# Transformer block with differential and latent attention, gating and routed experts

A Trainium2 kernel in Tile, and a series of changes to it. Each change is traced through the code, then its result is given.

The kernel runs 256 tokens as two tiles of 128 through projections, attention branches, gating and an expert layer. Weight slabs are loaded into numbered SBUF slots and split into `hi` and `lo` F32R parts on ScalarE and VectorE, and each contraction step issues three matmuls per output into a bank of PSUM. The eight banks are divided between accumulators, drawn by `acc_bank()`, and auxiliary uses, drawn by `bank()`, each with one buffer per tag. Generators registered with `b.stream` and queued loads are interleaved with the matmul units through `beat`. Tile orders conflicting reads and writes of a tile and holds a new tile back until the earlier tile of its slot is released.

## The inputs

The reference program's inputs, by name, type and shape:

~~~text
x: float32 [1, 256, 1024]
p: float32 [1, 1, 256, 256]
positions: int32 [1, 256]
w_in: float32 [1, 1024, 9216]
a_ln_g: float32 [1, 1024]
a_ln_b: float32 [1, 1024]
a_w_s: float32 [1, 8, 128, 128]
a_b_s: float32 [1, 8, 128]
b_lam_q1: float32 [1, 64]
b_lam_k1: float32 [1, 64]
b_lam_q2: float32 [1, 64]
b_lam_k2: float32 [1, 64]
b_subln_g: float32 [1, 128]
w_branch_a: float32 [1, 1024, 1024]
w_branch_b: float32 [1, 1024, 1024]
w_out: float32 [1, 1024, 1024]
w_ple: float32 [1, 256, 1024]
w_ple_gate: float32 [1, 1024, 1024]
ln_g: float32 [1, 1024]
ln_b: float32 [1, 1024]
c_2: float32 [1, 1024]
positions_2: int32 [1, 256]
w_mod_2: float32 [1, 1024, 6144]
b_mod_2: float32 [1, 6144]
g_mix_norm_2: float32 [1, 1024]
w_in_2: float32 [1, 1024, 4008]
b_forget_2: float32 [1, 8]
g_q_lat_2: float32 [1, 256]
w_q_up_2: float32 [1, 256, 768]
g_kv_lat_2: float32 [1, 128]
w_kv_up_2: float32 [1, 128, 1024]
w_o_mla_2: float32 [1, 512, 1024]
w_o_fox_2: float32 [1, 512, 1024]
w_out_2: float32 [1, 1024, 1024]
g_ffn_norm_2: float32 [1, 1024]
w_router_2: float32 [1, 1024, 64]
b_router_2: float32 [1, 64]
w_exp_gate_2: float32 [1, 64, 1024, 256]
w_exp_up_2: float32 [1, 64, 1024, 256]
w_exp_down_2: float32 [1, 64, 256, 1024]
w_sh_gate_2: float32 [1, 1024, 256]
w_sh_up_2: float32 [1, 1024, 256]
w_sh_down_2: float32 [1, 256, 1024]
g_final_2: float32 [1024]
~~~

## The kernel

This version passes the check below. Parts that the changes do not touch are left out, as marked.

~~~python
import math
from collections import deque
from contextlib import ExitStack
import numpy as np
import concourse.bass as bass
import concourse.tile as tile
from concourse import mybir
from concourse._compat import with_exitstack
F32 = mybir.dt.float32
F32R = mybir.dt.float32r
BF16 = mybir.dt.bfloat16
I32 = mybir.dt.int32
AF = mybir.ActivationFunctionType
OP = mybir.AluOpType
AX = mybir.AxisListType
PSUM = bass.MemoryType.PSUM
P = 128
D = 1024
KT = 8
NEG = -1.0e30
ALPHA = 2.0 ** 0.25
LAM_INIT = 0.8 - 0.6
NSLOT = 22
FINE = 6
NE = 64
FIXED = 6
HEAVY = 32
GROUPS = "HHLHHLHHLHHL"
SH_AT = 6
FAR = 4096.0
def dram(ap, offset, dims):
    return bass.AP(tensor=ap.tensor, offset=ap.offset + offset, ap=dims)
MOD_AT = {12, 13, 15, 17, 20, 22, 25, 27, 30, 31, 34, 37, 40, 42, 45, 47, 49, 64, 66, 68, 70, 72, 74, 76}
class Lazy:
    def __init__(self, b, *what):
        self.b, self.what, self.t, self.pending = b, what, None, False
    def get(self):
        assert not self.pending, self.what
        if self.t is None:
            self.t = self.b.slot(*self.what)
        return self.t
    def __getitem__(self, key):
        return self.get()[key]
class Slab:
    def __init__(self, pieces, kts, cols, uses):
        self.pieces, self.kts, self.cols, self.uses = pieces, kts, cols, uses
        self.raw = self.hi = self.lo = None
        self.split = 0
class Builder:
    def __init__(self, ctx, tc):
        self.tc, self.nc = tc, tc.nc
        self.slot_pool = ctx.enter_context(tc.tile_pool(name="slots", bufs=1))
        self.keep = ctx.enter_context(tc.tile_pool(name="keep", bufs=1))
        self.work_ctx = ctx.enter_context(ExitStack())
        self.early = self.work_ctx.enter_context(tc.tile_pool(name="early", bufs=1))
        self.work = self.work_ctx.enter_context(tc.tile_pool(name="work", bufs=2))
        self.psum = ctx.enter_context(tc.tile_pool(name="psum", bufs=1, space=PSUM))
        self.acc_banks, self.aux_banks = deque([0, 1, 2]), deque([3, 4, 5, 6, 7])
        self.free_slots = deque(range(NSLOT))
        self.held = {}
        self.uid = 0
        self.loads = deque()
        self.reserve = 0
        self.late_reserve = 3
        self.waiting, self.max_waiting = 0, 5
        self.pieces = deque()
        self.pairs = 0
        self.max_pairs = 3
        self.streams = []
        self.n_slabs = 0
        self.fixed = None
        self.smalls = deque()
        self.extras, self.hold, self.quiet, self.beats = deque(), False, False, 0
        self.extra = deque()
        self.ordered = False
    def name(self, s):
        self.uid += 1
        return f"{s}_{self.uid}"
    def slot(self, shape, dtype, name):
        n = self.free_slots.popleft()
        pool = self.slot_pool if n < NSLOT else self.work
        t = pool.tile(shape, dtype, tag=f"slot{n}", name=self.name(name), bufs=1)
        self.held[id(t)] = (n, t)
        return t
    def lazy(self, shape, dtype, name):
        return Lazy(self, shape, dtype, name)
    def free(self, *tiles):
        for t in tiles:
            t = t.get() if isinstance(t, Lazy) else t
            n, _ = self.held.pop(id(t))
            self.free_slots.append(n)
    def const(self, shape, dtype, name):
        return self.keep.tile(shape, dtype, tag=name, name=name)
    def dense(self, shape, dtype, name):
        return self.early.tile(shape, dtype, tag=name, name=name)
    def tmp(self, shape, dtype, tag):
        size = 1
        for n in shape[1:]:
            size *= n
        kind, bufs = ("tiny", 12) if size <= 16 else ("small", 6) if size <= 64 else ("medium", 3) if size <= 128 else ("large", 4) if size <= 512 else ("huge", 2)
        if self.fixed:
            kind, bufs = tag, self.fixed.get(tag, 2)
        return self.work.tile(shape, dtype, tag=kind, name=self.name(tag), bufs=bufs)
    def next_work(self, fixed, more):
        self.work_ctx.close()
        self.fixed = fixed
        self.free_slots.extend(range(NSLOT, NSLOT + more))
        self.work = self.work_ctx.enter_context(self.tc.tile_pool(name="work2", bufs=2, reuse_waits="tile"))
    def _bank(self, n):
        return self.psum.tile([P, 512], F32, tag=f"bank{n}", name=self.name(f"bank{n}"))
    def bank(self):
        self.aux_banks.rotate(-1)
        return self._bank(self.aux_banks[-1])
    def acc_bank(self):
        self.acc_banks.rotate(-1)
        return self._bank(self.acc_banks[-1])
# ... lines 117 to 130 left out
    def add_slab(self, slab):
        first = self.n_slabs < FINE
        between = self.between if self.n_slabs == 0 else {}
        def load():
            slab.raw = self.slot([P, slab.kts, slab.cols], F32, "raw")
            slab.at = self.beats
            self.waiting += 1
            for src, c0, c1 in slab.pieces:
                if first:
                    for k in range(slab.kts):
                        self.nc.sync.dma_start(slab.raw[:, k, c0:c1], src[:, k])
                        if k in between:
                            between[k]()
                else:
                    self.nc.sync.dma_start(slab.raw[:, :, c0:c1], src)
        self.loads.append((load, False))
        for k in range(slab.kts):
# ... lines 148 to 154 left out
    def piece(self, force=False):
        slab, k = self.pieces[0]
        nc = self.nc
        if slab.raw is None or not force and self.beats - slab.at < 4:
            return False
        if k == 0:
            if self.pairs >= self.max_pairs or len(self.free_slots) < 2:
                return False
            self.pairs += 1
            if slab.kts * slab.cols <= D:
                slab.tiles = [self.slot([P, 2, slab.kts, slab.cols], F32R, "hi_lo")]
                slab.hi, slab.lo = slab.tiles[0][:, 0], slab.tiles[0][:, 1]
            else:
                slab.tiles = [self.slot([P, slab.kts, slab.cols], F32R, n) for n in ("hi", "lo")]
                slab.hi, slab.lo = slab.tiles
        nc.scalar.copy(slab.hi[:, k], slab.raw[:, k])
        nc.vector.tensor_tensor(slab.lo[:, k], slab.raw[:, k], slab.hi[:, k].bitcast(F32), op=OP.subtract)
        slab.split = k + 1
        if slab.split == slab.kts:
            self.free(slab.raw)
            self.waiting -= 1
        self.pieces.popleft()
        return True
    def need(self, slab):
        while slab.split < slab.kts:
            self.pump()
            while not self.piece(True):
                assert self.pairs < self.max_pairs and self.free_slots and self.loads, f"no room to split a weight slab: {self.pairs} {len(self.free_slots)} {[t.name for _, t in self.held.values()]}"
                self.pump(force=True)
    def unit(self, slab, t, act, k0, kt_all, outs, done=None, lo_last=False):
        nc = self.nc
        self.need(slab)
        steps = [(k, o, a, w) for k in range(slab.kts) for o in range(len(outs)) for a, w in ((0, slab.hi), (0, slab.lo), (1, slab.hi))]
        if lo_last == "w":
            steps.sort(key=lambda step: step[3] is slab.lo)
        elif lo_last:
            steps.sort(key=lambda step: step[2])
        left = [3 * slab.kts] * len(outs)
        for i, (k, o, a, w) in enumerate(steps):
            ps, c0, n = outs[o]
            left[o] -= 1
            stop = k0 + slab.kts == kt_all and left[o] == 0
            if t is None:
                nc.tensor.matmul(ps, w[:, k, c0:c0 + n], act[a][:, k0 + k], start=(k0 == 0 and i == 0), stop=stop, skip_group_check=True)
            else:
                nc.tensor.matmul(ps, act[a][:, k0 + k, t * P:(t + 1) * P], w[:, k, c0:c0 + n],
                                 start=(k0 == 0 and left[o] == 3 * slab.kts - 1), stop=stop)
            if (i + 1) % (3 * len(outs)) == 0:
                if done and i + 1 == len(steps):
                    done()
                self.beat()
        slab.uses -= 1
        if slab.uses == 0:
            self.free(*slab.tiles)
            self.pairs -= 1
    def beat(self):
# ... lines 211 to 226 left out
        else:
            self.extras.popleft()
    def banks(self, n_acc):
        self.acc_banks, self.aux_banks = deque(range(n_acc)), deque(range(n_acc, 8))
    def stream(self, gen, wait=0):
        self.streams.append([gen, wait])
        return gen
    def run_extra(self):
        step, j = self.extras[0]
        while not step(j, True):
            self.pump(force=True)
        self.extras.popleft()
    def finish(self, gen):
        self.streams = [s for s in self.streams if s[0] is not gen]
        for _ in gen:
            pass
# ... lines 243 to 250 left out
    def rsqrt(self, out, in_, mul, eps):
        nc = self.nc
        t = self.tmp(list(out.shape), F32, f"rs{out.shape[1]}")
        nc.vector.tensor_scalar(t, in_, mul, eps, op0=OP.mult, op1=OP.add)
        nc.gpsimd.tensor_tensor(out, t, self.neg_half[:, :out.shape[1]], op=OP.pow)
    def split_T(self, src, t, hi, lo, kts, k_base=0, k_src=0, contiguous=False, scale=None):
        nc = self.nc
        for k in range(0, kts, 4):
            n = min(4, kts - k)
            ps = self.bank()
            for j in range(n):
                f = k_src + k + j
                c = src[:, f::kts] if contiguous else src[:, f * P:(f + 1) * P]
                nc.tensor.transpose(ps[:, j * P:(j + 1) * P], c, self.ident)
            v = ps[:, :n * P].rearrange("p (k n) -> p k n", k=n)
            h = hi[:, k_base + k:k_base + k + n, t * P:(t + 1) * P]
            l = lo[:, k_base + k:k_base + k + n, t * P:(t + 1) * P]
            if scale is None:
                nc.scalar.copy(h, v)
                nc.vector.tensor_tensor(l, v, h.bitcast(F32), op=OP.subtract)
            else:
                nc.scalar.activation(h, v, AF.Copy, scale=scale)
                nc.vector.scalar_tensor_tensor(l, v, scale, h.bitcast(F32), op0=OP.mult, op1=OP.subtract)
            yield
    def scaled_T(self, src, t, hi, lo, kts, scale, shift=None):
        nc = self.nc
        for k in range(0, kts, 4):
# ... lines 278 to 299 left out
def tile_block(ctx: ExitStack, tc: tile.TileContext, a: dict, out: bass.AP, taps=None):
# ... lines 301 to 304 left out
    def tap(name, view):
        if name in taps:
            nc.sync.dma_start(taps[name], view.get() if isinstance(view, Lazy) else view)
# ... lines 308 to 321 left out
    def load_x(t, c, n=1):
        cc = slice(c * 512, (c + n) * 512)
        nc.sync.dma_start(x_sb[:, t, cc], x_in[:, t, cc])
# ... lines 325 to 327 left out
    def warm_up(n):
        for _ in range(n):
            nc.tensor.matmul(warm[:, :P], ones, ident, start=True, stop=True, skip_group_check=True)
# ... lines 331 to 333 left out
    gate_f = b.const([P, D], F32, "gate_f")
    def room(lo, hi, tile=gate_f, **dims):
        v = tile[:, lo:hi]
        return v.rearrange(f"p ({' '.join(dims)} x) -> p {' '.join(dims)} x", **dims) if dims else v
    smalls = []
    def small(shape, dtype, name, *srcs, slow=False, keep=False, at=None):
# ... lines 340 to 343 left out
        return t
    def by_feature(name, lo, n):
        return a[name][0, lo:lo + n].rearrange("(p k) -> p k", p=P)
    pos_i = small([P, 2], I32, "pos_i", a["positions"][0].rearrange("(t p) -> p t", p=P), slow=True)
# ... lines 348 to 364 left out
    def tables(pos, fr, cosv, sinv):
        w = fr.shape[1]
        pos_f = b.tmp([P, 2], F32, "pos_f")
        nc.vector.tensor_copy(pos_f, pos)
        ang, turns, s_h, c_h, mag = (b.tmp([P, 2, w], F32, n) for n in ("ang", "turns", "s_h", "c_h", "mag"))
        for t in range(2):
            nc.vector.tensor_scalar(ang[:, t], fr, pos_f[:, t:t + 1], None, op0=OP.mult)
        big = 1.5 * 2.0 ** 23
        nc.vector.tensor_scalar(turns, ang, 1.0 / (2 * math.pi), big, op0=OP.mult, op1=OP.add)
        nc.vector.tensor_scalar(turns, turns, -big, None, op0=OP.add)
        c1 = 6.28125
        c2 = 2029.0 / 2.0 ** 20
        for c in (c1, c2, 2 * math.pi - c1 - c2):
            nc.vector.scalar_tensor_tensor(ang, turns, -c, ang, op0=OP.mult, op1=OP.add)
        nc.vector.scalar_tensor_tensor(mag, ang, -1.0, ang, op0=OP.mult, op1=OP.max)
        nc.scalar.activation(s_h, ang, AF.Sin, scale=0.5)
        nc.scalar.activation(c_h, mag, AF.Sin, bias=half_pi, scale=-0.5)
        nc.vector.tensor_tensor(mag, s_h, c_h, op=OP.mult)
        nc.vector.tensor_scalar(sinv[:, :, w:], mag, 2.0, None, op0=OP.mult)
        nc.vector.tensor_scalar(sinv[:, :, :w], mag, -2.0, None, op0=OP.mult)
        nc.vector.tensor_tensor(mag, s_h, s_h, op=OP.mult)
        nc.vector.tensor_scalar(cosv[:, :, :w], mag, -2.0, 1.0, op0=OP.mult, op1=OP.add)
        nc.vector.tensor_copy(cosv[:, :, w:], cosv[:, :, :w])
# ... lines 388 to 390 left out
    def plan_slab(key, pieces, kts, cols, uses=2):
        slab = Slab(pieces, kts, cols, uses)
        plan.setdefault(key, []).append(slab)
        b.add_slab(slab)
# ... lines 395 to 397 left out
        def load():
            t.pending = False
            for dst, src in parts:
                nc.sync.dma_start(dst(t.get()), src)
        b.loads.append((load, late))
        return t
    def plan_rows(name, srcs):
        return plan_load([P, 2, D], name, [(lambda t, i=i: t[:, i], dram(src, off, [[0, P], [1, D]])) for i, (src, off) in enumerate(srcs)])
    def rows(w, kt_all, contiguous):
        return w.rearrange("(p k) n -> p k n" if contiguous else "(k p) n -> p k n", p=P)
# ... lines 408 to 417 left out
    mod_dram = ctx.enter_context(tc.tile_pool(name="mod_dram", bufs=1, space=bass.MemoryType.DRAM))
    def mod_finish(blk):
        acc = mod_acc[blk]
        yield 6
        ps = b.bank()
        for j in range(4):
            nc.tensor.matmul(ps[32 * j:32 * j + 32], ones[:, :32], acc[:, j * 512:(j + 1) * 512], start=True, stop=True)
        rows = acc[:, :512]
        nc.scalar.copy(rows, ps)
        line = mod_dram.tile([4, 512], F32, name=f"mod_line_{blk}", tag=f"mod_line_{blk}")
        nc.scalar.dma_start(line, rows[0::32])
        yield 8
        flat = line.rearrange("a n -> (a n)")
        for half in range(2):
            part = 2 * blk + half
            v = flat[half * D:(half + 1) * D]
            if part in (2, 5):
                all_g = acc[:, D:2 * D]
                nc.scalar.dma_start(all_g, dram(v, 0, [[0, P], [1, D]]))
            else:
                col = acc[:, 512 + KT * half:512 + KT * (half + 1)]
                nc.scalar.dma_start(col, v.rearrange("(p k) -> p k", p=P))
        yield 8
        for half in range(2):
            part = 2 * blk + half
            if part in (2, 5):
                g = gate_m if part == 2 else gate_f
                nc.vector.tensor_tensor(g, all_g, g, op=OP.add)
            else:
                m = mod_col[:, {0: 0, 1: 1, 3: 2, 4: 3}[part]]
                nc.vector.tensor_tensor(m, acc[:, 512 + KT * half:512 + KT * (half + 1)], m, op=OP.add)
        b.free(acc)
        yield
    mod_streams = []
    def mod_ready(blk):
        while len(mod_streams) <= blk:
            b.run_extra()
        for m in mod_streams[:blk + 1]:
            b.finish(m)
    def mod_slab(blk, k):
        box = {}
        def load():
            box["raw"] = b.slot([P, 2 * D], F32, "wm")
            box["at"] = b.beats
            b.waiting += 1
            nc.sync.dma_start(box["raw"], w_mod[:, k, blk * 2 * D:(blk + 1) * 2 * D])
        def step(j, force=False):
            if "raw" not in box or not force and b.beats - box["at"] < 10:
                return False
            if k == 0 and j == 0:
# ... lines 468 to 470 left out
            d = mod_acc[blk][:, j * 512:(j + 1) * 512]
            r = box["raw"][:, j * 512:(j + 1) * 512]
            if k == 0:
                nc.vector.tensor_scalar(d, r, c_col[:, 0:1], None, op0=OP.mult)
            else:
                nc.vector.scalar_tensor_tensor(d, r, c_col[:, k:k + 1], d, op0=OP.mult, op1=OP.add)
            if j == 3:
                b.free(box["raw"])
                b.waiting -= 1
                if k == KT - 1:
                    mod_streams.append(b.stream(mod_finish(blk)))
            return True
        def add():
            b.loads.append((load, False))
            for j in range(4):
                b.extras.append((step, j))
# ... lines 487 to 490 left out
    cs = {}
    for key, c0 in (("q", 3072), ("k", 4096), ("v", 5120), ("za", 2048), ("zb", 6144), ("ga", 7168), ("gb", 8192), ("va", 1024), ("ua", 0)):
        cs[key, 0], cs[key, 1] = c0, c0 + 512
        if key == "k":
# ... lines 495 to 572 left out
    class Gemm:
# ... lines 574 to 578 left out
        def unit(self, i, t, lo_last=False):
            if self.ps[t] is None:
                self.ps[t] = b.acc_bank()
            ps = self.ps[t][:, :self.cols]
            last = i == len(self.slabs) - 1
            outs = [(ps, 0, self.cols)]
            if self.by_feature:
                outs = [(ps[:, 2 * P * j:2 * P * (j + 1)], P * (2 * t + j), P) for j in range(2)]
            b.unit(self.slabs[i], None if self.by_feature else t, self.act, 4 * i, self.kt_all, outs, (lambda: self.post(t, ps)) if last else None, lo_last)
        def run(self, tiles=(0, 1), lo_last=False):
            for i in range(len(self.slabs)):
                for t in tiles:
                    self.unit(i, t, lo_last if i == 0 else False)
    def slot_r(name, kts=KT):
        return b.lazy([P, kts, 2 * P], F32R, name)
    xT = (slot_r("xTh"), slot_r("xTl"))
    q_sb = b.lazy([P, 2, D], F32, "q")
    k_sb = b.lazy([P, 2, D], F32, "k")
    def rope_post(dst, c):
        def post(t, ps):
            v = ps.rearrange("p (h d) -> p h d", d=64)
            m1 = b.tmp([P, 8, 64], F32, "m1")
            m2 = b.tmp([P, 8, 64], F32, "m2")
            nc.vector.tensor_tensor(m1, v, cos_t[:, t, None, :].to_broadcast([P, 8, 64]), op=OP.mult)
            nc.vector.tensor_tensor(m2[:, :, :32], v[:, :, 32:], sin_t[:, t, None, :32].to_broadcast([P, 8, 32]), op=OP.mult)
            nc.vector.tensor_tensor(m2[:, :, 32:], v[:, :, :32], sin_t[:, t, None, 32:].to_broadcast([P, 8, 32]), op=OP.mult)
            nc.vector.tensor_tensor(dst[:, t, c * 512:(c + 1) * 512].rearrange("p (h d) -> p h d", d=64), m1, m2, op=OP.add)
        return post
    def features(tile, c, j):
        return tile[:, 1024 * c + 512 * j:1024 * c + 512 * (j + 1)]
    def raw_post(dst, c):
        def post(j, ps):
            nc.scalar.copy(features(dst, c, j), ps)
        return post
    def copy_post(dst, c):
        def post(t, ps):
            nc.scalar.copy(dst[:, t, c * 512:(c + 1) * 512], ps)
        return post
    gq = [Gemm(("q", c), 512, KT, xT, rope_post(q_sb, c)) for c in range(2)]
    gk = [Gemm(("k", c), 512, KT, xT, rope_post(k_sb, c)) for c in range(2)]
    b.reserve = 2
    b.pump()
    for _ in b.split_T(x_sb[:, 0], 0, *xT, 4):
        pass
    warm_up(3)
    def rest_of_x():
        yield from b.split_T(x_sb[:, 1], 1, *xT, 4)
        yield 1
        yield from b.split_T(x_sb[:, 0], 0, *xT, 4, 4, 4)
        yield 1
        yield from b.split_T(x_sb[:, 1], 1, *xT, 4, 4, 4)
    b.stream(rest_of_x(), 1)
    def early():
        tables(pos_i, freq, cos_t, sin_t)
        yield 14
        c_sig = b.tmp([P, KT], F32, "c_sig")
        nc.scalar.activation(c_sig, c_col, AF.Sigmoid)
        nc.gpsimd.tensor_tensor(c_col, c_col, c_sig, op=OP.mult)
        yield 25
        tables(pos_i2, freq[:, 0:32:2], cos_2, sin_2)
    b.stream(early(), 10)
    wsT = gate_m.rearrange("p (g n) -> p g n", g=8)
    def prep_ws():
        ws_m = b.slot([P, 8, P], F32, "ws_m")
        nc.gpsimd.affine_select(ws_m, ws_raw.get(), pattern=[[0, 8], [-1, P]], compare_op=OP.is_ge, fill=0.0, base=0, channel_multiplier=1)
        b.free(ws_raw)
        yield 10
        for j in range(2):
            ps = b.bank()
            for g in range(4):
                nc.tensor.transpose(ps[:, g * P:(g + 1) * P], ws_m[:, 4 * j + g], ident)
            nc.scalar.copy(wsT[:, 4 * j:4 * j + 4], ps.rearrange("p (g s) -> p g s", g=4))
            yield
# ... lines 652 to 655 left out
    def prep_p():
        for t in range(2):
            yield from b.split_T(p_sb[:, t], t, *pT, 2)
        b.free(p_sb)
    neg_lam = b.dense([P, 1], F32, "neg_lam")
    def prep_lam():
# ... lines 662 to 665 left out
        nc.scalar.activation(sm, sm, AF.Exp)
        nc.vector.tensor_tensor(neg_lam, sm[:, 1:2], sm[:, 0:1], op=OP.subtract)
        nc.vector.tensor_scalar(neg_lam, neg_lam, -LAM_INIT, None, op0=OP.add)
        yield
    s_lam = b.stream(prep_lam(), 20)
# ... lines 671 to 674 left out
    for i, g in enumerate(gq + gk):
        if i == 2:
            b.stream(prep_ws())
        if i == 3:
            b.stream(prep_p())
        g.run(lo_last="w" if i == 0 else False)
    qT = b.lazy([P, 8, 2 * P], F32, "qT")
    kT = b.lazy([P, 8, 2 * P], F32, "kT")
    def head_T(src, dst, scale):
        for t in range(2):
            for j in range(2):
# ... lines 686 to 692 left out
    def prep_qk():
        yield from head_T(q_sb, qT, 0.125)
        yield from head_T(k_sb, kT, 1.0)
# ... lines 696 to 738 left out
    def diff_out(h):
        aT, rec = dh.pop(h)
        ps = b.bank()
        vh = gv_sb[:, :, h * P:(h + 1) * P]
        nc.tensor.matmul(ps[:, :P], aT[:, :P], vh[:, 0], start=True, stop=True)
        nc.tensor.matmul(ps[:, P:2 * P], aT[:, P:2 * P], vh[:, 0], start=True, stop=False)
        nc.tensor.matmul(ps[:, P:2 * P], aT[:, 2 * P:], vh[:, 1], start=False, stop=True)
        for t in range(2):
            oh = o_sb[:, t, h * P:(h + 1) * P]
            nc.vector.tensor_scalar(oh, ps[:, t * P:(t + 1) * P], rec[:, t, 0:1], None, op0=OP.mult)
            junk = b.tmp([P, P], F32, "junk")
            nc.scalar.activation(junk, oh, AF.Square, accum_out=ssq[:, t, h:h + 1])
    def attention1():
        yield from b.skewed(range(8), (diff_scores, diff_T, diff_out), 3)
        b.free(qT, kT, gv_sb)
    s_att = b.stream(attention1())
    zb = b.lazy([P, 2, D], F32, "zb")
    gzb = [Gemm(("zb", c), 512, KT, xT, copy_post(zb, c)) for c in range(2)]
    for g in gza:
        g.run()
    def sig_post(dst, c):
        def post(t, ps):
            nc.scalar.activation(dst[:, t, c * 512:(c + 1) * 512], ps, AF.Sigmoid)
        return post
    def gate_post(dst, c):
        def post(j, ps):
            nc.scalar.activation(features(dst, c, j), ps, AF.Sigmoid)
        return post
    sga = b.lazy([P, 2 * D], F32, "sga")
    sgb = b.lazy([P, 2 * D], F32, "sgb")
    ggb = [Gemm(("gb", c), 512, KT, xT, gate_post(sgb, c), True) for c in range(2)]
    gga = [Gemm(("ga", c), 512, KT, xT, gate_post(sga, c), True) for c in range(2)]
    for g in gzb:
        g.run()
    def silu(z):
        for t in range(2):
            for j in range(2):
                s = b.tmp([P, 512], F32, "sg")
                zc = features(z, t, j) if z is za else z[:, t, j * 512:(j + 1) * 512]
                nc.scalar.activation(s, zc, AF.Sigmoid)
                nc.vector.tensor_tensor(zc, zc, s, op=OP.mult)
                yield 6
    for g in gga:
        g.run()
    b.finish(s_att)
    s_zb = b.stream(silu(zb))
    ggb[0].run()
    b.finish(s_zb)
    s_za = b.stream(silu(za))
    rs_o = b.dense([P, 2, 8], F32, "rs_o")
    ybT = (slot_r("ybTh"), slot_r("ybTl"))
    def gate_b():
        rf = rs_o.rearrange("p t h -> p (t h)")
        b.rsqrt(rf, ssq.rearrange("p t h -> p (t h)"), 1.0 / P, 1e-5)
        nc.gpsimd.tensor_scalar(sub_g, sub_g, 1.0 - LAM_INIT, None, op0=OP.mult)
        yield 5
        for t in range(2):
            ov = o_sb[:, t].rearrange("p (h d) -> p h d", d=P)
            nc.vector.tensor_tensor(ov, ov, rs_o[:, t, :, None].to_broadcast([P, 8, P]), op=OP.mult)
            yield
            nc.vector.tensor_tensor(o_sb[:, t], o_sb[:, t], zb[:, t], op=OP.mult)
            yield
        for t in range(2):
            yield 2
            yield from b.split_T(o_sb[:, t], t, *ybT, KT, scale=sub_g)
        tap("yb", o_sb)
        b.free(o_sb, zb)
    s_gb = b.stream(gate_b())
    va = b.lazy([P, 2, D], F32, "va")
    va_st = b.dense([P, 2, 2, 6], F32, "va_st")
    def va_post(c):
        def post(t, ps):
            d = va[:, t, c * 512:(c + 1) * 512]
            nc.scalar.activation(d, ps, AF.Gelu)
            nc.vector.bn_stats(va_st[:, t, c], d)
        return post
    gva = [Gemm(("va", c), 512, KT, xT, va_post(c)) for c in range(2)]
    ggb[1].run()
    b.finish(s_za)
    ua = b.lazy([P, 2 * D], F32, "ua")
    def ua_post(c):
        def post(j, ps):
            d = features(ua, c, j)
            nc.scalar.activation(d, ps, AF.Gelu)
            nc.vector.tensor_tensor(d, d, features(za, c, j), op=OP.mult)
        return post
    gua = [Gemm(("ua", c), 512, KT, xT, ua_post(c), True) for c in range(2)]
    for g in gva:
        g.run()
    def layer_norm(t, src, st, gain, bias_ap, out_ap, eps):
        mv = b.tmp([P, 2], F32, "mv")
# ... lines 830 to 833 left out
        for c in range(2):
            cc = slice(c * 512, (c + 1) * 512)
            nc.vector.scalar_tensor_tensor(src[:, cc], src[:, cc], mv[:, 0:1], gain[:, cc], op0=OP.subtract, op1=OP.mult)
            nc.vector.scalar_tensor_tensor(out_ap[:, cc], src[:, cc], rs, bias_ap[:, cc], op0=OP.mult, op1=OP.add)
        yield 2
    def ln_va():
        for t in range(2):
            yield from layer_norm(t, va[:, t], va_st[:, t], lnp[:, 0], lnp[:, 1], va[:, t], 1e-5)
        b.free(lnp)
    s_lnva = b.stream(ln_va())
    def split_into(dst, c, j, val):
        f = slice(4 * c + 2 * j, 4 * c + 2 * j + 2)
        v = val.rearrange("p (k n) -> p k n", k=2)
        nc.scalar.copy(dst[0][:, f], v)
        nc.vector.tensor_tensor(dst[1][:, f], v, dst[0][:, f].bitcast(F32), op=OP.subtract)
    def branch_b_post(c):
        def post(j, ps):
            d = features(sgb, c, j)
            nc.vector.tensor_tensor(d, ps, d, op=OP.mult)
        return post
# ... lines 854 to 859 left out
    def gating():
        for j in range(4):
# ... lines 862 to 868 left out
            nc.vector.tensor_tensor(m.rearrange("p (g t n) -> p g t n", g=2, t=2), ps.rearrange("p (g t n) -> p g t n", g=2, t=2),
                                    bs[:, 2 * j:2 * j + 2, None, :].to_broadcast([P, 2, 2, P]), op=OP.add)
            nc.vector.tensor_tensor(d, m, d, op=OP.mult)
            split_into(yaT, j // 2, j % 2, d)
# ... lines 873 to 884 left out
    for g in gbb:
        g.run()
    b.finish(s_ya)
    b.free(*ybT)
    for dst, m in ((gate_m, 2), (gate_f, 5)):
        nc.sync.dma_start(dst, dram(a["b_mod_2"], m * D, [[0, P], [1, D]]))
    base = b.lazy([P, 2, D], F32, "base")
    gpg = [Gemm(("pg", c), 512, KT, xT, sig_post(base, c)) for c in range(2)]
    gba[0].run()
    gba[1].run()
    b.free(*yaT)
    def ple_post(c):
        def post(t, ps):
            d = base[:, t, c * 512:(c + 1) * 512]
            nc.vector.tensor_tensor(d, ps, d, op=OP.mult)
            nc.vector.scalar_tensor_tensor(d, x_sb[:, t, c * 512:(c + 1) * 512], ALPHA, d, op0=OP.mult, op1=OP.add)
        return post
    x1_st = b.dense([P, 2, 2, 6], F32, "x1_st")
    def mix_post(c):
        def post(t, ps):
            d = base[:, t, c * 512:(c + 1) * 512]
            nc.vector.tensor_tensor(d, ps, d, op=OP.add)
            nc.vector.bn_stats(x1_st[:, t, c], d)
        return post
    gmx = [Gemm(("mx", c), 512, KT, mT, mix_post(c)) for c in range(2)]
    for g in gpg:
        g.run()
    b.free(*xT)
    b.free(sga, sgb)
    gpl = [Gemm(("pl", c), 512, 2, pT, ple_post(c)) for c in range(2)]
    b.banks(5)
    for g in gpl:
        g.unit(0, 0)
    x1 = base
    hT = (slot_r("hTh"), slot_r("hTl"))
    scale_m = b.dense([P, KT], F32, "scale_m")
    mod_ready(0)
    nc.vector.scalar_tensor_tensor(scale_m, mod_col[:, 1], 1.0, g_mix, op0=OP.add, op1=OP.mult)
    def rms_scale(t, src, dst):
        ss = b.tmp([P, 2], F32, "ss")
        for c in range(2):
            cc = slice(c * 512, (c + 1) * 512)
            nc.scalar.activation(dst[:, cc], src[:, cc], AF.Square, accum_out=ss[:, c:c + 1])
        rs = b.tmp([P, 1], F32, "rms_rs")
        nc.vector.tensor_tensor(rs, ss[:, 0:1], ss[:, 1:2], op=OP.add)
        b.rsqrt(rs, rs, 1.0 / D, 1e-6)
        nc.vector.tensor_scalar(dst, src, rs, None, op0=OP.mult)
    xn = b.lazy([P, 2, D], F32, "xn")
    def enter2(t):
        yield from layer_norm(t, x1[:, t], x1_st[:, t], lnx[:, 0], lnx[:, 1], x1[:, t], 1e-5)
        rms_scale(t, x1[:, t], xn[:, t])
        yield (4, 8)[t]
        b.quiet = True
        yield 1
        yield from b.scaled_T(xn[:, t], t, *hT, KT, scale_m, mod_col[:, 0])
        b.quiet = False
    b.max_pairs = 6
# ... lines 942 to 950 left out
    b.free(*mT)
    b.banks(3)
    b.finish(s_e0)
    s_e1 = b.stream(enter2(1))
# ... lines 955 to 960 left out
    def lat_post(t, ps):
        nc.scalar.copy(lat[:, t], ps)
    def head_post(dst):
        def post(t, ps):
            nc.scalar.copy(dst[:, t, :, 0:64], ps.rearrange("p (h d) -> p h d", d=64))
        return post
    def fv_post(t, ps):
        nc.scalar.copy(vv[:, 1, t], ps)
# ... lines 969 to 993 left out
    def latents():
# ... lines 995 to 1002 left out
        nc.vector.tensor_scalar(tm[:, 1], ss[:, 1], 1.0 / 128, 1e-6, op0=OP.mult, op1=OP.add)
        nc.gpsimd.tensor_tensor(rs, tm.rearrange("p a t -> p (a t)"), b.neg_half[:, :4], op=OP.pow)
        yield 4
        for t in range(2):
            nc.vector.tensor_scalar(lat[:, t, :256], lat[:, t, :256], rs[:, t:t + 1], None, op0=OP.mult)
            nc.vector.tensor_scalar(lat[:, t, 256:384], lat[:, t, 256:384], rs[:, 2 + t:3 + t], None, op0=OP.mult)
        for t in range(2):
            kp = b.tmp([P, 1, 32], F32, "kpe")
            rope_small(kp, lat[:, t, None, 384:416], t, 1)
            nc.gpsimd.tensor_copy(k_mla[:, t, :, 64:96], kp.to_broadcast([P, 8, 32]))
        yield 3
        for t in range(2):
            yield from b.scaled_T(lat[:, t, :256], t, latT[:, 0, 0:2], latT[:, 1, 0:2], 2, g_ql)
            yield from b.scaled_T(lat[:, t, 256:384], t, latT[:, 0, 2:3], latT[:, 1, 2:3], 1, g_kvl)
    def forget():
        z = b.tmp([P, 2, 8], F32, "z")
# ... lines 1019 to 1027 left out
        yield 6
        ps = b.bank()
        nc.tensor.matmul(ps[:, 0:8], upper, logf[:, 0], start=True, stop=True)
        nc.tensor.matmul(ps[:, 8:16], upper, logf[:, 1], start=True, stop=False)
        nc.tensor.matmul(ps[:, 8:16], ones, logf[:, 0], start=False, stop=True)
        for t in range(2):
            v = ps[:, 8 * t:8 * t + 8]
            nc.vector.tensor_scalar(fq[:, t, :, 64], v, 8.0, None, op0=OP.mult)
            nc.vector.tensor_scalar(fk[:, t, :, 65], v, -8.0, None, op0=OP.mult)
        yield
    def lat_chain():
        yield from latents()
        yield from forget()
    s_lat = b.stream(lat_chain())
    g_fq.run((1,))
    b.max_pairs = 4
    g_fk.run((1,))
    b.finish(s_lat)
    def q_up_post(t, half, ps):
        v = ps.rearrange("p (h d) -> p h d", d=96)
        d = q_mla[:, t, 4 * half:4 * half + 4]
        nc.scalar.copy(d[:, :, :64], v[:, :, :64])
        rope_small(d[:, :, 64:], v[:, :, 64:], t, 4)
    def kv_up_post(t, half, ps):
        v = ps.rearrange("p (h d) -> p h d", d=128)
        nc.scalar.copy(k_mla[:, t, 4 * half:4 * half + 4, :64], v[:, :, :64])
        nc.vector.tensor_copy(vv[:, 0, t, 256 * half:256 * half + 256].rearrange("p (h d) -> p h d", d=64), v[:, :, 64:])
    oT = {}
    def o_T(which):
        if which not in oT:
            oT[which] = b.slot([P, 2, 4, 2 * P], F32R, which)
        return oT[which][:, 0], oT[which][:, 1]
    def heads_T(src, width, dst, scale):
        for t in range(2):
            for j in range(2):
                ps = b.bank()
                for h in range(4):
                    nc.tensor.transpose(ps[:width, h * P:(h + 1) * P], src[:, t, 4 * j + h], ident)
                nc.scalar.mul(dst[:width, 4 * j:4 * j + 4, t * P:(t + 1) * P], ps[:width].rearrange("p (h n) -> p h n", h=4), scale)
                yield 1
    def soft_heads(qT, kT, width, v, which):
        st = {}
        def scores(h):
            sc = b.bank()
            for t in range(2):
                nc.tensor.matmul(sc[:, P * t:P * (2 * t + 1)], qT[:width, h, P * t:P * (t + 1)], kT[:width, h, :P * (t + 1)],
# ... lines 1074 to 1088 left out
        def transposed(h):
            pr = st[h]
            ps = b.bank()
            for j in range(3):
                nc.tensor.transpose(ps[:, j * P:(j + 1) * P], pr[:, j * P:(j + 1) * P], ident)
            st[h] = b.tmp([P, 384], F32, "aT2")
            nc.vector.tensor_copy(st[h], ps[:, :384])
        def weighted(h):
            if h % 2 == 0:
                return
            ps = b.bank()
            for t in range(2):
                for e in range(2):
                    nc.tensor.matmul(ps[64 * e:64 * e + 64, P * t:2 * P], v[:, t, (h - 1 + e) * 64:(h + e) * 64],
                                     st[h - 1 + e][:, 2 * P * t:2 * P + P * t], start=(t == 0), stop=(t == 1), skip_group_check=True)
            hi, lo = (p[:, h // 2] for p in o_T(which))
            nc.scalar.copy(hi, ps[:, :2 * P])
            nc.vector.tensor_tensor(lo, ps[:, :2 * P], hi.bitcast(F32), op=OP.subtract)
        return b.skewed(range(8), (scores, transposed, weighted), 1)
    def attention2(q_src, k_src, width, v, scale, which):
        qT = b.lazy([P, 8, 2 * P], F32, "qT2")
        kT = b.lazy([P, 8, 2 * P], F32, "kT2")
        yield from heads_T(q_src, width, qT, scale)
        b.free(lat_fq if which == "of" else q_src)
        yield from heads_T(k_src, width, kT, 1.0)
        b.free(k_src)
        yield from soft_heads(qT, kT, width, v, which)
        b.free(qT, kT)
    ready = []
    def attention_all():
        yield from attention2(fq, fk, 66, vv[:, 1], 0.125, "of")
        assert ready
        yield from attention2(q_mla, k_mla, 96, vv[:, 0], 1.0 / math.sqrt(96.0), "om")
    s_at = b.stream(attention_all())
    g_fv.run()
    Ga = b.lazy([P, 2 * D], F32, "Ga")
    Gb = b.lazy([P, 2 * D], F32, "Gb")
    g_gates = [Gemm((key, c), 512, KT, hT, raw_post(dst, c), True) for key, dst in (("Gb", Gb), ("Ga", Ga)) for c in range(2)]
    for i, (key, k0, cols, kts, post) in enumerate((("qup", 0, 384, 2, q_up_post), ("kvup", 2, 512, 1, kv_up_post))):
        act = (latT[:, 0, k0:k0 + kts], latT[:, 1, k0:k0 + kts])
        for t in range(2):
            pss = [b.bank() for _ in range(2)]
            b.unit(plan[key][0], t, act, 0, kts, [(pss[c][:, :cols], cols * c, cols) for c in range(2)])
            for c in range(2):
                post(t, c, pss[c][:, :cols])
            g_gates[0].unit(i, t)
    b.free(latT)
    ready.append(True)
    b.max_pairs = 3
    for g in g_gates[1:]:
        g.run()
    b.free(*hT)
    def gates2(g):
        for t in range(2):
            h = g[:, t * D:(t + 1) * D]
            nc.scalar.activation(h, h, AF.Sigmoid)
    def of_post(c):
        def post(j, ps):
            d = features(Gb, c, j)
            nc.vector.tensor_tensor(d, ps, d, op=OP.mult)
        return post
    def om_post(c):
        def post(j, ps):
            d = features(Ga, c, j)
            nc.vector.tensor_tensor(d, ps, d, op=OP.mult)
            nc.vector.tensor_tensor(d, d, features(Gb, c, j), op=OP.add)
            split_into(m2T, c, j, d)
        return post
    m2T = (slot_r("m2Th"), slot_r("m2Tl"))
    gates2(Gb)
    for c in range(2):
        Gemm(("of", c), 512, 4, o_T("of"), of_post(c), True).run()
    b.free(oT["of"])
    b.finish(s_at)
    b.free(vv)
    gates2(Ga)
    Gemm(("om", 0), 512, 4, o_T("om"), om_post(0), True).run()
    Gemm(("om", 1), 512, 4, o_T("om"), om_post(1), True).run()
    b.free(oT["om"])
    b.late_reserve = 1
    b.free(Ga, Gb)
    mod_ready(2)
    x2 = x1
    def mix2_post(c):
        def post(t, ps):
            d = x2[:, t, c * 512:(c + 1) * 512]
            s = b.tmp([P, 512], F32, "gm")
            nc.vector.tensor_tensor(s, ps, gate_m[:, c * 512:(c + 1) * 512], op=OP.mult)
            nc.vector.tensor_tensor(d, s, d, op=OP.add)
        return post
# ... lines 1179 to 1189 left out
    def h2_T(t):
        for k in range(0, KT, 4):
            ps = b.bank()
            for j in range(4):
                nc.tensor.transpose(ps[:, j * P:(j + 1) * P], xh[:, t, k + j::KT], ident)
            for j in range(4):
# ... lines 1196 to 1199 left out
                else:
                    nc.scalar.activation(o, i, AF.Identity, scale=sc, bias=bi)
    def router(t):
        ps = b.bank()
        for k in range(KT):
            nc.tensor.matmul(ps[:, :64], h2[:, k, t * P:(t + 1) * P], w_r[:, k], start=(k == 0), stop=(k == KT - 1))
        nc.scalar.activation(score[:, t], ps[:, :64], AF.Sigmoid)
# ... lines 1207 to 1213 left out
    def shared_gate(t, ps):
        g = sh[t]
        nc.scalar.activation(g, ps[:, :256], AF.Sigmoid)
        nc.vector.tensor_tensor(g, ps[:, :256], g, op=OP.mult)
        nc.vector.tensor_tensor(g, ps[:, 256:], g, op=OP.mult)
# ... lines 1219 to 1235 left out
    FILL, DONE = -3.0e38, -2.0e38
# ... lines 1237 to 1278 left out
    def split_xh(t):
        x_t = xh[:, t].rearrange("p (f k) -> p f k", k=KT)
        hi, lo = (v[:, t].rearrange("p k f -> p f k") for v in (xh_hi, xh_lo))
        nc.scalar.copy(hi, x_t)
        nc.gpsimd.tensor_tensor(lo, x_t, hi.bitcast(F32), op=OP.subtract)
# ... lines 1284 to 1368 left out
    def seed():
        for t in range(2):
            for c in range(2):
                nc.vector.tensor_copy(moe[t][c], x2[:, t, c * 512:(c + 1) * 512])
        b.free(x2)
# ... lines 1374 to 1396 left out
    NS = len(steps)
# ... lines 1398 to 1485 left out
    def spread(c):
        cc = slice(c * 512, (c + 1) * 512)
        ps = b._bank(2)
        nc.tensor.matmul(ps, ones[0:1], fin[0:1, 0, cc], start=True, stop=True)
        nc.scalar.copy(fin[:, 1, cc], ps)
# ... lines 1491 to 1533 left out
    def measure(t, c):
        nc.scalar.activation(junk, moe[t][c], AF.Square, accum_out=ss[:, t, c:c + 1])
    def gained(t, c):
        cc = slice(c * 512, (c + 1) * 512)
        nc.vector.tensor_tensor(res[:, t, cc], moe[t][c], fin[:, 1, cc], op=OP.mult)
# ... lines 1539 to 1612 left out
_OUTS = [((1, 256, 1024), "float32")]
def kernel(**inputs):
# ... lines 1615 to 1618 left out
    for name, value in inputs.items():
        arr = np.ascontiguousarray(value)
        arrays[f"in_{name}_dram"] = arr
        aps[name] = nc.dram_tensor(f"in_{name}_dram", arr.shape, mybir.dt.from_np(arr.dtype), kind="ExternalInput").ap()
    out = nc.dram_tensor("out_0_dram", _OUTS[0][0], F32, kind="ExternalOutput").ap()
# ... lines 1624 to 1628 left out
~~~

## The check

Each version is built for the chip and then run in the instruction-level simulator with its race detector on. The run must end, and the outputs must be finite and agree with the reference within bounds. A version can fail by a data race (a PSUM bank conflict among them), a semaphore race, a deadlock, NaN or inf, wrong values, a read of memory that it has not written, or a refusal by the build. The simulator fills memory that was never written with NaN and refuses most reads of bytes that still belong to an earlier tile. Tile gives a tile its slot at its first write; tiles of one tag take their slots in the order in which the code first writes them, while other ready work may be reordered; a deadlock over slots is found when the kernel is built.

## Change 1, to the kernel above

~~~diff
--- before.py
+++ after.py
@@ -441,11 +441,21 @@
         for half in range(2):
             part = 2 * blk + half
             if part in (2, 5):
-                g = gate_m if part == 2 else gate_f
-                nc.vector.tensor_tensor(g, all_g, g, op=OP.add)
+                for c in range(2):
+                    ps = b.bank()
+                    nc.tensor.matmul(ps, ones, acc[:, half * D + c * 512:half * D + (c + 1) * 512], start=True, stop=True)
+                    g = (gate_m if part == 2 else gate_f)[:, c * 512:(c + 1) * 512]
+                    nc.vector.tensor_tensor(g, ps, g, op=OP.add)
+                    yield
             else:
+                ps = b.bank()
+                v = acc[:, half * D:(half + 1) * D].rearrange("p (f k) -> p k f", k=KT)
+                for k in range(KT):
+                    nc.tensor.matmul(ps[:, k:k + 1], v[:, k], ones[:, 0:1], start=True, stop=True)
+                    if k % 4 == 3:
+                        yield
                 m = mod_col[:, {0: 0, 1: 1, 3: 2, 4: 3}[part]]
-                nc.vector.tensor_tensor(m, acc[:, 512 + KT * half:512 + KT * (half + 1)], m, op=OP.add)
+                nc.vector.tensor_tensor(m, ps[:, :KT], m, op=OP.add)
         b.free(acc)
         yield
     mod_streams = []
@@ -602,7 +612,7 @@
             nc.vector.tensor_tensor(m1, v, cos_t[:, t, None, :].to_broadcast([P, 8, 64]), op=OP.mult)
             nc.vector.tensor_tensor(m2[:, :, :32], v[:, :, 32:], sin_t[:, t, None, :32].to_broadcast([P, 8, 32]), op=OP.mult)
             nc.vector.tensor_tensor(m2[:, :, 32:], v[:, :, :32], sin_t[:, t, None, 32:].to_broadcast([P, 8, 32]), op=OP.mult)
-            nc.vector.tensor_tensor(dst[:, t, c * 512:(c + 1) * 512].rearrange("p (h d) -> p h d", d=64), m1, m2, op=OP.add)
+            nc.gpsimd.tensor_tensor(dst[:, t, c * 512:(c + 1) * 512].rearrange("p (h d) -> p h d", d=64), m1, m2, op=OP.add)
         return post
     def features(tile, c, j):
         return tile[:, 1024 * c + 512 * j:1024 * c + 512 * (j + 1)]
~~~

The modulation finish now sums `acc` over partitions with `ones` matmuls and adds from PSUM into `gate_m`, `gate_f` and `mod_col`, and the final rope add moves to `nc.gpsimd`. Two things are to be checked: whether `acc` still holds the unreduced per-partition products wherever the new matmuls read it, and whether each `ps` from `b.bank()` stays its owner's across the yields until its add.

`mod_finish` first reduces each 512-column chunk `j` of `acc` into `ps[32 * j:32 * j + 32]`. `nc.scalar.copy(rows, ps)` writes that result over `acc[:, :512]`, so partitions 32j to 32j+31 now hold the finished sum Sj. The DMAs then write `col` into columns 512 to 527, or `all_g` over `acc[:, D:2 * D]` for parts 2 and 5. These lines stay, and the new matmuls are traced after them on the same tile, so Tile orders them to read the later contents.

For part 0, the columns below 512 therefore sum to 32·(S0+S1+S2+S3) instead of S0. For part 5, columns 1024 to 2047 hold the finished gate in all 128 partitions, and `ones` returns 128 times it into `gate_f`. Part 3 reads the same region after part 2 was broadcast there.

Each `ps` is its own tile, and a later request for its bank waits for a release that depends on every accessor, the add included. The banks hold; `mod_col` and `gate_f` receive wrong sums.

Verdict: it gives wrong values.

Result: the version gave wrong values.

~~~text
output 0 (1, 256, 1024): relative error 1.416e+00 (under 2e-2 is asked for); farthest at (0, 39, 663): -55.87828826904297 for 55.757179260253906
~~~

## Change 2, to the kernel above

~~~diff
--- before.py
+++ after.py
@@ -790,8 +790,11 @@
     def gate_b():
         rf = rs_o.rearrange("p t h -> p (t h)")
         b.rsqrt(rf, ssq.rearrange("p t h -> p (t h)"), 1.0 / P, 1e-5)
-        nc.gpsimd.tensor_scalar(sub_g, sub_g, 1.0 - LAM_INIT, None, op0=OP.mult)
-        yield 5
+        for t in range(2):
+            zv = zb[:, t].rearrange("p (h d) -> p h d", d=P)
+            nc.gpsimd.tensor_tensor(zv, zv, sub_g[:, None, :].to_broadcast([P, 8, P]), op=OP.mult)
+            yield 2
+        nc.vector.tensor_scalar(rf, rf, 1.0 - LAM_INIT, None, op0=OP.mult)
         for t in range(2):
             ov = o_sb[:, t].rearrange("p (h d) -> p h d", d=P)
             nc.vector.tensor_tensor(ov, ov, rs_o[:, t, :, None].to_broadcast([P, 8, P]), op=OP.mult)
@@ -800,7 +803,7 @@
             yield
         for t in range(2):
             yield 2
-            yield from b.split_T(o_sb[:, t], t, *ybT, KT, scale=sub_g)
+            yield from b.split_T(o_sb[:, t], t, *ybT, KT)
         tap("yb", o_sb)
         b.free(o_sb, zb)
     s_gb = b.stream(gate_b())
~~~

The gain `sub_g` is now multiplied into `zb` on `nc.gpsimd` instead of scaling `split_T`, and `1.0 - LAM_INIT` is applied to `rs_o`. Two things are to be checked: whether the factor `1.0 - LAM_INIT` enters `o_sb` exactly once through `rs_o`, and whether `sub_g` holds, in every partition, the per-feature gains along the free axis that the broadcast against `zv` takes.

`rf` is a view of `rs_o`. `b.rsqrt` fills it, and the new `nc.vector.tensor_scalar` multiplies it by `1.0 - LAM_INIT`, which is 0.8. Each `ov` is multiplied by `rs_o` once, and the old scaling of `sub_g` is gone. The factor enters `o_sb` exactly once.

In the kernel above `sub_g` is passed as `scale` to `nc.scalar.activation(h, v, AF.Copy, scale=scale)`. The Trainium skill's ScalarE page allows an immediate or a `[128,1]` per-partition operand there, so `sub_g` is one column. It is applied after `nc.tensor.transpose`, where partition d is feature d of a head, so row d holds the gain of feature d.

In `zv` the partitions are tokens and the last axis is the feature. `sub_g[:, None, :].to_broadcast([P, 8, P])` repeats the single value of row p over 8 heads and 128 features. Token p of each tile is thus multiplied throughout by the gain of feature p, and the gain no longer follows the feature. `split_T` no longer supplies it, so `ybT` carries wrong products.

Verdict: it gives wrong values.

Result: the version gave wrong values.

~~~text
output 0 (1, 256, 1024): relative error 3.292e-01 (under 2e-2 is asked for); farthest at (0, 139, 52): 21.474397659301758 for -22.66614532470703
~~~

## Change 3, to the kernel above

~~~diff
--- before.py
+++ after.py
@@ -633,7 +633,7 @@
         yield 14
         c_sig = b.tmp([P, KT], F32, "c_sig")
         nc.scalar.activation(c_sig, c_col, AF.Sigmoid)
-        nc.gpsimd.tensor_tensor(c_col, c_col, c_sig, op=OP.mult)
+        nc.vector.tensor_tensor(c_col, c_col, c_sig, op=OP.mult)
         yield 25
         tables(pos_i2, freq[:, 0:32:2], cos_2, sin_2)
     b.stream(early(), 10)
@@ -776,7 +776,7 @@
                 s = b.tmp([P, 512], F32, "sg")
                 zc = features(z, t, j) if z is za else z[:, t, j * 512:(j + 1) * 512]
                 nc.scalar.activation(s, zc, AF.Sigmoid)
-                nc.vector.tensor_tensor(zc, zc, s, op=OP.mult)
+                nc.gpsimd.tensor_tensor(zc, zc, s, op=OP.mult)
                 yield 6
     for g in gga:
         g.run()
~~~

The product of `c_col` and `c_sig` moves from `nc.gpsimd` to `nc.vector`, and the product in `silu` moves from `nc.vector` to `nc.gpsimd`. Two things are to be checked: whether each `s` from `b.tmp` keeps its buffer until the `nc.gpsimd` product has read it, with no cycle of waits, and whether every `mod_slab` step reads `c_col` after the `nc.vector` product.

`s` has 512 elements per partition, so `tmp` files it under `large` with 4 buffers, and each `silu` call writes four of them. ScalarE writes `s`, and the product then reads `s` and `zc`, both in SBUF, which GpSimd can reach. A buffer is released only after all its accessors, so a later `large` tile that takes the buffer of an `s` waits for a product traced before it. That product needs only its own sigmoid and an already traced `zc`; every wait points backwards and no cycle forms. `b.finish(s_zb)` precedes the creation of `gate_b`, and `b.finish(s_za)` precedes `gua`, so their readers are traced after the new writes and Tile makes them wait. The product works within each partition, so no Q7 core reads what another wrote.

The `c_col` product stays at its place in `early`, after `yield 14`. The engine does not enter the order of tracing, and the kernel above would already use the raw `c_col` if a `mod_slab` step came first. Each step therefore reads `c_col` behind the product, with the dependency tracked on VectorE as well.

Verdict: it passes the check.

Result: the version passed the check.

## Change 4, to the kernel above

~~~diff
--- before.py
+++ after.py
@@ -66,6 +66,7 @@
         self.pieces = deque()
         self.pairs = 0
         self.max_pairs = 3
+        self.on_pool = (1, 3)
         self.streams = []
         self.n_slabs = 0
         self.fixed = None
@@ -168,7 +169,8 @@
                 slab.tiles = [self.slot([P, slab.kts, slab.cols], F32R, n) for n in ("hi", "lo")]
                 slab.hi, slab.lo = slab.tiles
         nc.scalar.copy(slab.hi[:, k], slab.raw[:, k])
-        nc.vector.tensor_tensor(slab.lo[:, k], slab.raw[:, k], slab.hi[:, k].bitcast(F32), op=OP.subtract)
+        eng = nc.gpsimd if k in self.on_pool else nc.vector
+        eng.tensor_tensor(slab.lo[:, k], slab.raw[:, k], slab.hi[:, k].bitcast(F32), op=OP.subtract)
         slab.split = k + 1
         if slab.split == slab.kts:
             self.free(slab.raw)
~~~

The subtraction that forms `slab.lo` in `piece` now runs on `nc.gpsimd` for `k` of 1 and 3 and on `nc.vector` otherwise. Two things are to be checked: whether the slot of `slab.raw` is rewritten only after the subtractions of both engines have read it, and whether `nc.gpsimd` writes the same `F32R` remainder from SBUF operands as `nc.vector` does.

In `piece`, ScalarE and one subtracting engine read `slab.raw[:, k]`. With four pieces, `k` of 0 and 2 goes to `nc.vector` and `k` of 1 and 3 to `nc.gpsimd`. `self.free(slab.raw)` runs only when `slab.split == slab.kts`, after all four subtractions are traced. The next tile of that slot waits at its first write for a release that depends on all accessors of `raw`, so it waits for both engines. Each subtraction waits for its load, its `hi` copy and the release of the earlier tile in the slot of `lo`, all of which rest on work traced earlier, and adds no wait on later work.

`raw`, `hi` and `lo` all come from `self.slot`, hence from SBUF, so the rule that GpSimd has no PSUM access is kept. Both engines receive the F32 `raw` and `hi` read through `bitcast(F32)`. The Trainium skill's GPSIMD page says its ordinary elementwise path computes in fp32, and VectorE is fp32 internally, so the difference is the same; `split_xh` in the kernel above already forms such a `lo` on `nc.gpsimd`. The two engines write disjoint `k` of `lo`, and the matmuls wait for the parts they read.

Verdict: it passes the check.

Result: the version passed the check.
